# A change to a kernel

A Trainium2 kernel in raw Bass. Each change is traced through the code before it is run; then its result is given, and at the end why.

## The inputs

From the reference program:

~~~python
D_MODEL = 1024
BATCH = 1
SEQ = 512
DEPTH = 2
HEAD_DIM = 64
A_HEADS = 8
A_KV_HEADS = 2
A_GROUP = A_HEADS // A_KV_HEADS
A_WINDOW = 128
A_BLOCK = 128
A_BAND_BLOCKS = 3
B_HEADS = 8
GRID_W = 64
B_MAX_ROWS = 8
B_WIN_C = 16
B_QBLOCK_C = 16
B_KBAND_C = 32
FFN_HIDDEN = -(-8 * D_MODEL // (3 * 256)) * 256
ROPE_THETA = 10000.0
EPS = 1e-6
NEG = -1e30
A_Q_W = A_HEADS * HEAD_DIM
A_KV_W = A_KV_HEADS * HEAD_DIM
B_W = B_HEADS * HEAD_DIM
IN_WIDTHS = [A_Q_W, A_KV_W, A_KV_W, B_W, B_W, B_W, D_MODEL, D_MODEL]
IN_COLS = sum(IN_WIDTHS)
IN_SPLITS = np.cumsum(IN_WIDTHS)[:-1].tolist()
RET_HEADS = 4
RET_HEAD_DIM = 128
RET_WIDTH = RET_HEADS * RET_HEAD_DIM
RET_CHUNK = 128
ROPE_BASE = 10000.0
HGRN_HEADS = 4
HGRN_HEAD_DIM = 128
HGRN_WIDTH = HGRN_HEADS * HGRN_HEAD_DIM
HGRN_CHUNK = 32
CONV_WIDTH = 512
CONV_KERNEL = 31
N_BRANCH = 3
D_FF = 2816
FFN_CONV_KERNEL = 3
ALPHA = (2.0 * DEPTH) ** 0.25
BETA = (8.0 * DEPTH) ** -0.25
LN_EPS = 1e-5
D_IN = sum(IN_SEGMENTS)
def setup_inputs(seed=0):
    out = dict(first_inputs(seed))
    for name, value in second_inputs(seed + 1).items():
        if name != "x":
            out[name + "_2"] = value
    return out
def setup_inputs(seed=0):
    import zlib
    import numpy as np
    out = dict(_drawn_inputs(seed))
    spreads = {}
    factors = {'attn_norm_g': 2.806,
     'q_norm_a': 8.0,
     'k_norm_a': 8.0,
     'sink_a': 8.0,
     'q_norm_b': 6.513,
     'k_norm_b': 6.383,
     'conv_ln_g_2': 2.845,
     'conv_ln_b_2': 2.936}
    for name, (base, spread) in spreads.items():
        noise = np.random.default_rng([zlib.crc32(name.encode()), seed]).standard_normal(out[name].shape)
        drawn = base * np.exp(spread * noise) if base else spread * noise
        out[name] = __import__('jax').numpy.asarray(drawn.astype(out[name].dtype))
    for name, factor in factors.items():
        out[name] = (out[name] * factor).astype(out[name].dtype)
    return out
~~~

## The kernel

This version passes the check below. Parts that the changes do not touch are left out, as marked.

~~~python
# ... lines 1 to 3 stand in the diff
P = 128
SEQ = 512
TT = SEQ // P
D = 1024
DC = D // P
DEPTH = 2
PANEL = 2048
RAW_SLOTS = 3
HI_SLOTS = 2
EPS1 = 1e-6
EPS2 = 1e-5
NEG = -1e30
ALPHA = (2.0 * DEPTH) ** 0.25
FFN_CHUNKS = 22
FFN_PARTS = ((0, 8), (8, 8), (16, 6))
A_HEADS = 8
REL_ROW, REL_ROWS, REL_PAD = 31, 15, 16
# ... lines 21 to 37 left out
V2, NV2 = offsets(VEC2)
# ... lines 39 to 45 left out
    def mark(self, eng, *names):
        self.count[eng] += 1
        for name in names:
            assert name not in self.found, name
            self.found[name] = (eng, self.count[eng])
        return self.sems[eng], 1
    def after(self, *name):
        if self.known is None:
            return self.sems["pe"], 1
        eng, count = self.known[name]
        return self.sems[eng], count
class Ring:
    def __init__(self, n, first=0):
        self.n, self.first, self.i, self.owner, self.slot, self.prev = n, first, 0, {}, {}, {}
    def take(self, name):
        s = self.first + self.i % self.n
        self.i += 1
        assert name not in self.slot, name
        self.slot[name], self.prev[name] = s, self.owner.get(s)
        self.owner[s] = name
class Schedule:
    def __init__(self):
        self.items, self.loads, self.splits = [], [], 0
        self.wide, self.small, self.long = Ring(3, 0), Ring(4, 3), Ring(1, 7)
# ... lines 70 to 73 left out
    def add(self, *item):
        self.items.append(item)
# ... lines 76 to 87 left out
    def bias(self, l, h):
        self.loads.append(("bias", (l, h), 0, None))
    def ada_rows(self, l, j):
# ... lines 91 to 97 stand in the diff
        self.last_use[n] = cols[-1][1]
        if k_outer:
# ... lines 100 to 108 stand in the diff
        for i, (cc, job) in enumerate(cols):
            for k0 in range(0, nk, size):
                def piece(i=i, cc=cc, job=job, k0=k0):
# ... lines 112 to 121 left out
    def temp(self, ring, n, name):
        self.tmp.setdefault(ring, Ring(n)).take(name)
    def bank(self, job):
        return next(r.slot[job] for r in (self.wide, self.small, self.long) if job in r.slot)
# ... lines 126 to 138 left out
def rms_chunk(s, l, w, c):
    s.add("h", l, w, c)
    rms_sum(s, l, w, c)
# ... lines 142 to 144 left out
def schedule_one():
# ... lines 146 to 165 left out
    for l in range(DEPTH):
# ... lines 167 to 209 left out
        def gap(pieces=1):
# ... lines 211 to 295 left out
                bias_pair(g + 1)
# ... lines 297 to 303 stand in the diff
    return s
# ... lines 305 to 324 left out
def mixer_panels():
# ... lines 326 to 333 left out
    ahead = ret[0] + ret[1] + conv(0) + ret[2] + conv(1) + ret[3] + conv(2) + hgrn[0] + conv(3) + hgrn[1]
# ... lines 335 to 357 stand in the diff
            s.product(n, 8, 256, [(i, ("fg", l, c)) for i, c in enumerate(cs)], ("H", l, "ffn"), k_outer=(u0 + j == 0))
            n += 1
            if root and u0 + j == 0:
                root()
            between()
            for c in cs:
                s.temp("fs", 2, ("fs", l, c))
                s.temp("fa", 2, ("fa", l, c))
                s.temp("silu", 4, ("silu", l, c))
                s.add("evfg", l, c)
            if root:
                for c in cs:
                    s.add("gated", l, c)
            s.product(n, 8, 256, [(i, ("fu", l, c)) for i, c in enumerate(cs)], ("H", l, "ffn"))
            n += 1
            between()
            for c in cs:
# ... lines 375 to 396 stand in the diff
    ahead, behind = mixer_panels()
    narrow = {i: NARROW_WORDS for i in range(PANELS2 - 4, PANELS2)}
    narrow.update({i: PROJ_WORDS for i, p in enumerate(ahead + behind) if p[0] == "yp"})
# ... lines 400 to 405 stand in the diff
                s.temp("hf", 2, ("hf", l, "mix", k))
                s.add("h", l, "mix", k)
# ... lines 408 to 471 left out
        for i, (kind, a, b) in enumerate(ahead + behind):
# ... lines 473 to 492 left out
            else:
                cols, rhs, nk, then = [(j, ("yp", l, a, b + j)) for j in range(2)], ("Y", l, MIX_FROM[a]), 4, mixed
            if i == 0:
                s.product(n, nk, 256, cols, rhs, k_outer=True)
                for _, job in cols:
                    then(job)
            else:
                for piece in s.lazy_product(n, nk, 256, cols, rhs, then):
                    piece()
# ... lines 502 to 530 stand in the diff
    def __init__(self, nc, tag, at, end):
        self.nc, self.tag, self.at, self.end = nc, tag, at, end
    def put(self, name, shape, dtype=F32, size=4):
        words = int(np.prod(shape[1:]))
        t = self.nc.alloc_sbuf_tensor_at(f"{name}_{self.tag}", shape, dtype, offset=self.at)
        self.at += (words * size + 31) // 32 * 32
        assert self.at <= self.end, (name, self.at, self.end)
        return t
# ... lines 539 to 543 left out
    def again(self, start, end):
        return Map(self.nc, self.tag, start, end)
# ... lines 546 to 558 left out
class Common:
    def __init__(self, nc, tag, s, steps, keep, mem, landed):
        self.nc, self.tag, self.s, self.steps, self.keep, self.landed = nc, tag, s, steps, keep, landed
# ... lines 562 to 564 left out
        self.wlo = [over.put(f"wlo{i}", [P, PANEL], R32) for i in range(RAW_SLOTS)]
        self.whi = [mem.put(f"whi{i}", [P, PANEL], R32) for i in range(HI_SLOTS)]
        self.Hhi = mem.put("Hhi", [P, DC, SEQ], R32)
        self.Hlo = mem.put("Hlo", [P, DC, SEQ], R32)
    def reuse(self, eng, name):
        prev = self.s.before(name)
        if prev is not None:
            eng.wait_ge(*self.steps.after("free", prev))
    def load_panels(self, sp, weights, load_bias=None, load_cond=None, load_ada=None, load_x=None, load_masks=None):
        for kind, src, words, n in self.s.loads:
# ... lines 575 to 589 left out
    def split_hi(self, act, n, words):
# ... lines 591 to 593 left out
        self.nc.scalar.activation(self.whi[n % HI_SLOTS][:, 0:words], self.raw[n % RAW_SLOTS][:, 0:words],
                                  ACT.Copy).then_inc(*self.steps.mark("act", ("whi", n)))
    def split_lo(self, dve, n, words):
        dve.wait_ge(*self.steps.after("whi", n))
        self.nc.vector.tensor_tensor(self.wlo[n % RAW_SLOTS][:, 0:words], self.raw[n % RAW_SLOTS][:, 0:words],
                                     self.whi[n % HI_SLOTS][:, 0:words].bitcast(F32),
                                     ALU.subtract).then_inc(*self.steps.mark("dve", ("wlo", n)))
    def products(self, pe, seen, n, width, pieces, nk, rhs):
        whi = self.whi[n % HI_SLOTS][:, 0:PANEL].rearrange("p (k n) -> p k n", n=width)
        wlo = self.wlo[n % RAW_SLOTS][:, 0:PANEL].rearrange("p (k n) -> p k n", n=width)
        if ("w", n) not in seen:
# ... lines 605 to 633 stand in the diff
        return self.s.tmp[ring].slot[name]
    def root(self, act, dve, job, rs, scale, eps):
        nc, steps = self.nc, self.steps
        tile = self.rs[self.slot("rs", rs)][:]
        if act is not None:
            self.reuse(act, rs)
            act.wait_ge(*steps.after(*job))
            nc.scalar.activation(tile, self.out_of(job)[:], ACT.Sqrt, bias=self.keep.eps[eps][:, 0:1],
                                 scale=scale).then_inc(*steps.mark("act", ("root",) + rs, ("free", job)))
        if dve is not None:
            dve.wait_ge(*steps.after("root", *rs))
            nc.vector.reciprocal(tile, tile).then_inc(*steps.mark("dve", ("recip",) + rs))
        return tile
def gate_stage(k, act, l, br, c):
    s, steps = k.s, k.steps
    job, sg = ("gate", l, br, c), ("sg", l, br, c)
# ... lines 650 to 654 left out
    nc, steps = k.nc, k.steps
    job, sg, ym, mt = ("yp", l, br, c), ("sg", l, br, c), ("ym", l, c), ("mt", l, br, c)
# ... lines 657 to 660 left out
        dst, name = (y, ym) if br == 0 else (k.mt[k.slot("mt", mt)][:], mt)
# ... lines 662 to 675 left out
    nc, steps = k.nc, k.steps
# ... lines 677 to 683 left out
def build_tables(nc, dve, act, steps, name, pos_i, inv, tmp, cos, sin, known_pos):
# ... lines 685 to 696 left out
        for f, (turn, dst) in enumerate(((0.25, cos), (0.0, sin))):
# ... lines 698 to 721 left out
    if act is not None:
        for f, dst in enumerate((cos, sin)):
            act.wait_ge(*steps.after(name, f, 7))
            nc.scalar.activation(dst, rs[f % len(rs)], ACT.Sin).then_inc(*steps.mark("act", (name, f)))
class Keep:
    def __init__(self, nc, mem):
        self.X = mem.put("X", [P, DC, SEQ])
        self.mod = mem.put("mod", [P, DEPTH, 48])
# ... lines 730 to 744 stand in the diff
    with ExitStack() as ctx:
# ... lines 746 to 748 left out
        steps = Steps(sems, known)
# ... lines 750 to 755 left out
        mem = io["mem"]("b1")
        keep = io["keep"]
        k = Common(nc, "b1", s, steps, keep, mem, landed)
        k.bank = [ctx.enter_context(t) for t in psum_banks(nc, "b1")]
        bd64 = mem.put("bd64", [P, P])
        rot64 = mem.put("rot64", [P, P])
        vec = mem.put("vec", [P, DEPTH, NV1])
# ... lines 763 to 766 left out
        ulow = mem.at
        k.Uhi, k.Ulo = mem.put("Uhi", [P, DC, SEQ], R32), mem.put("Ulo", [P, DC, SEQ], R32)
        area = mem.at
        QA, KD, VA = mem.put("QA", [P, 4, SEQ]), mem.put("KD", [P, 2, SEQ]), mem.put("VA", [P, TT, P])
# ... lines 771 to 774 left out
        QB, KB, VB = mem.put("QB", [P, 4, SEQ]), mem.put("KB", [P, 4, SEQ]), mem.put("VB", [P, TT, 4 * P])
# ... lines 776 to 781 left out
        qa, RX, EQ = mem.put("qa", [P, SEQ]), mem.put("RX", [P, SEQ]), mem.put("EQ", [P, SEQ])
        k.rs = [qa, mem.put("rs", [P, SEQ])]
# ... lines 784 to 788 left out
        vf, k.sq = shared("vf", ulow + 3 * upper, 2), shared("sq", ulow + 3 * upper + upper // 2, 2)
        t1, t2 = shared("t1", sc_at, 2), shared("t2", sc_at + upper // 2, 1)[0]
        k.ym = shared("ym", area, 7) + [ym7]
        mm = mem.again(area_b, bm_at)
        k.Mhi, k.Mlo = mm.put("Mhi", [P, DC, SEQ], R32), mm.put("Mlo", [P, DC, SEQ], R32)
# ... lines 794 to 801 left out
        after, mark, slot, reuse = steps.after, steps.mark, k.slot, k.reuse
        X = keep.X
# ... lines 804 to 808 left out
        def vcol(l, name, c=0):
            j = V1[name] + c
            return vec[:, l, j:j + 1]
# ... lines 812 to 861 left out
                        nc.gpsimd.tensor_tensor(qa[:], qa[:], k.sq[slot("sq", ("sq", l, w, c))][:], ALU.add)\
# ... lines 863 to 892 left out
        def _(act):
# ... lines 894 to 900 left out
            for kind, *a in s.items:
# ... lines 902 to 909 left out
                elif kind == "ssq":
# ... lines 911 to 918 left out
                    nc.scalar.activation(dst, X[:, c], ACT.Square).then_inc(*mark("act", ("sq", l, w, c)))
                elif kind == "rstd":
                    l, w = a
                    act.wait_ge(*after("ss", l, w))
# ... lines 923 to 926 left out
                    nc.scalar.activation(RX[:], k.out_of(("ss", l, w))[:], ACT.Sqrt, bias=keep.eps[EPS1][:, 0:1],
                                         scale=1.0 / D).then_inc(*mark("act", ("norm", l, w), ("free", ("ss", l, w))))
                elif kind == "h":
                    l, w, c = a
                    if l > 0 or w == "ffn":
                        act.wait_ge(*after("x", l, w, c))
                    elif c % (DC // X_PARTS) == 0:
# ... lines 934 to 940 stand in the diff
                        continue
# ... lines 942 to 1011 left out
        def _(dve):
            dve.wait_ge(gain_landed, 16)
            for kind, *a in s.items:
# ... lines 1015 to 1023 left out
                elif kind == "rstd":
                    l, w = a
                    if w == "attn":
                        dve.wait_ge(*after("ss", l, w))
                        nc.vector.tensor_scalar(EQ[:], k.out_of(("ss", l, w))[:], EPS1 / D, EPS1 * EPS1, ALU.mult,
                                                ALU.add).then_inc(*mark("dve", ("eq", l)))
                    dve.wait_ge(*after("norm", l, w))
# ... lines 1031 to 1037 stand in the diff
                        .then_inc(*mark("dve", ("h", l, w, c)))
                elif kind == "evz":
# ... lines 1040 to 1066 left out
                    nc.vector.scalar_tensor_tensor(out=rs, in0=k.out_of(("ss", l, c))[:], scalar=1.0 / 64, in1=EQ[:],
                                                   op0=ALU.mult, op1=ALU.add)\
# ... lines 1069 to 1240 left out
                    nc.tensor.matmul(k.out_of(("ss", l, w))[:], keep.ones[:], qa[:], start=True, stop=True)\
# ... lines 1242 to 1246 left out
                    nc.tensor.matmul(k.out_of(("ss", l, c))[:], bd64[:], k.sq[slot("sq", ("sq", l, c))][:],
                                     start=True, stop=True).then_inc(*mark("pe", ("ss", l, c), ("free", ("sq", l, c))))
# ... lines 1249 to 1317 left out
def block_two(nc, io, known):
    from contextlib import ExitStack
    s = schedule_two()
    with ExitStack() as ctx:
# ... lines 1322 to 1324 left out
        steps = Steps(sems, known)
        landed = [sem(f"panel_landed{i}") for i in range(RAW_SLOTS)]
        const_landed, table_landed, out_landed = sem("const_landed"), sem("table_landed"), sem("out_landed")
        mem, keep, d, end = io["mem"]("b2"), io["keep"], io["dram"], io["end"]
        k = Common(nc, "b2", s, steps, keep, mem, landed)
        k.bank = [ctx.enter_context(t) for t in psum_banks(nc, "b2")]
# ... lines 1331 to 1336 stand in the diff
        ulo_at = mem.at
        k.Ulo = mem.put("Ulo", [P, 12, SEQ], R32)
        cos, sin = mem.put("cos", [P, SEQ]), mem.put("sin", [P, SEQ])
        area = mem.at
# ... lines 1341 to 1347 left out
        RQ, RK, VV, GG = ([mem.put(f"{n}{i}", [P, SEQ]) for i in range(2)] for n in ("RQ", "RK", "VV", "GG"))
# ... lines 1349 to 1353 left out
        k.sq = [mem.put(f"sq{i}", [P, SEQ]) for i in range(2)]
        k.rs = [mem.put(f"rs{i}", [P, SEQ]) for i in range(2)]
# ... lines 1356 to 1361 left out
        TL = mem.again(um.at - SEQ * 4, um.at).put("TL", [P, SEQ])
        hf = [mem.again(ulow + i * SEQ * 4, ulow + (i + 1) * SEQ * 4).put(f"hf{i}", [P, SEQ]) for i in range(2)]
# ... lines 1364 to 1369 stand in the diff
        fs, fa = ([ff.put(f"{n}{i}", [P, SEQ]) for i in range(2)] for n in ("fs", "fa"))
        silu = [ff.put(f"silu{i}", [P, SEQ]) for i in range(4)]
        fw, fv = ([ff.put(f"{n}{i}", [P, SEQ]) for i in range(2)] for n in ("fw", "fv"))
        tab = mem.again(past_tables, end)
        tab_tmp = [tab.put(f"tab{i}", [P, SEQ]) for i in range(3)]
        invt = tab.put("inv", [P, 1])
        after, mark, slot, reuse = steps.after, steps.mark, k.slot, k.reuse
        X, nv, act_e, ng, nt = keep.X, nc.vector, nc.scalar, nc.gpsimd, nc.tensor
# ... lines 1378 to 1380 left out
        def buf(name):
            return ring[name[0]][slot(name[0], name)][:]
        def vcol(l, name, c=0):
            j = V2[name] + c
# ... lines 1385 to 1390 stand in the diff
            return ap.rearrange("p (b two l) -> p b two l", two=2, l=L)
# ... lines 1392 to 1401 left out
        def _(sp):
# ... lines 1403 to 1405 left out
            for dst, src in loads:
                sp.dma_start(dst, src).then_inc(const_landed, 16)
            k.load_panels(sp, d["w2"])
            for c in range(DC):
                sp.wait_ge(*after("xn", DEPTH - 1, "ffn", c))
                sp.dma_start(d["out"][:, c], X[:, c]).then_inc(out_landed, 16)
            sp.wait_ge(out_landed, 16 * DC)
        @block.gpsimd
        def _(pool):
            for kind, *a in s.items:
# ... lines 1416 to 1425 stand in the diff
                                ("hf", l, w, c))
# ... lines 1427 to 1451 left out
        def _(act):
# ... lines 1453 to 1457 left out
            for kind, *a in s.items:
# ... lines 1459 to 1523 left out
                elif kind == "evmix":
                    if a[1:] == [2, 0]:
# ... lines 1526 to 1539 stand in the diff
                    act.wait_ge(*after(*job))
                    reuse(act, dst)
                    act_e.activation(buf(dst), k.out_of(job)[:], ACT.Identity, bias=vcol(l, "fconv_b", ch),
                                     scale=vcol(l, "fconv_w", 3 * ch + 2)).then_inc(*mark("act", dst))
                    if kind == "evfg":
                        act.wait_ge(*after("ft", l, "fa", c, 0))
                        reuse(act, ("fs", l, c))
                        act_e.activation(buf(("fs", l, c)), buf(dst), ACT.Sigmoid).then_inc(*mark("act", ("fs", l, c)))
# ... lines 1548 to 1552 left out
        def _(dve):
            dve.wait_ge(const_landed, 16 * NCONST2)
            nv.memset(lb[:, 0], 0.0).then_inc(*mark("dve", ("lb0",)))
            nv.memset(oml[:, 0], 1.0).then_inc(*mark("dve", ("oml0",)))
            j0, j1 = V2["lb0"], V2["lb1"]
            nv.tensor_tensor(lb[:, 1], vec[:, 0, j1:j1 + 4], vec[:, 0, j0:j0 + 4], ALU.subtract)\
# ... lines 1559 to 1564 stand in the diff
                if kind == "split":
# ... lines 1566 to 1578 stand in the diff
                    z, job, sg = k.out_of(("z", l, t, i))[:], ("z", l, t, i), ("st", l, t, i)
# ... lines 1580 to 1631 left out
                    nv.tensor_tensor(acc[:, c], acc[:, c], buf(("rs", l)), ALU.mult).then_inc(*mark("dve", *names))
# ... lines 1633 to 1743 left out
                elif kind == "evout" or kind == "evdown":
                    l, c = a[0], a[-1]
                    w, part = ("mix", 0) if kind == "evout" else ("ffn", a[1])
# ... lines 1747 to 1782 stand in the diff
                    y, z = buf(dst), k.out_of(job)
                    dve.wait_ge(*after(*dst))
                    for tap in (1, 0):
# ... lines 1786 to 1789 left out
                        dve.wait_ge(*after("ft", l, dst[0], c, tap))
                    if kind == "evfg":
                        reuse(dve, ("silu", l, c))
                        dve.wait_ge(*after("fs", l, c))
                        nv.tensor_tensor(buf(("silu", l, c)), y, buf(("fs", l, c)), ALU.mult)\
                            .then_inc(*mark("dve", ("silu", l, c), ("free", ("fs", l, c)), ("free", dst)))
# ... lines 1796 to 1801 left out
        def _(pe):
            pe.wait_ge(const_landed, 16 * NCONST2)
            seen = set()
            for kind, *a in s.items:
# ... lines 1806 to 1876 left out
                elif kind == "hpv":
# ... lines 1878 to 1887 left out
                    mm.then_inc(*mark("pe", job, ("free", ("at", l, b, h)), ("free", ("VV", l, b, h))))
                elif kind == "cmean":
                    l = a[0]
                    reuse(pe, job)
                    for c in range(4):
                        pe.wait_ge(*after("cv", l, c, CONV_K - 1))
                        mm = nt.matmul(k.out_of(job)[:], keep.ones[:], acc[:, c], start=(c == 0), stop=(c == 3))
                    mm.then_inc(*mark("pe", job))
                elif kind == "css":
                    l = a[0]
                    reuse(pe, job)
                    for c in range(4):
                        sq = ("sq", l, "c", c)
                        pe.wait_ge(*after(*sq))
# ... lines 1902 to 1918 stand in the diff
    ones = np.ones((P, P), np.float32)
    bd64 = np.kron(np.eye(2), np.ones((64, 64))).astype(np.float32)
    def rotation(half):
# ... lines 1922 to 1949 left out
    nk, width = (rows[1] - rows[0]) // P, P * len(cols)
    part = w[rows[0]:rows[1]].reshape(nk, P, -1, P)[:, :, list(cols)]
# ... lines 1952 to 1979 left out
        for kind, u, v in sum(mixer_panels(), []):
# ... lines 1981 to 2003 left out
    pad = np.zeros(REL_PAD, np.float32)
# ... lines 2005 to 2019 left out
    keep = Keep(nc, low)
# ... lines 2021 to 2036 left out
~~~

## The check

Each version is built for the chip and then run in the instruction-level simulator with its race detector on. The run must end, and the outputs must be finite and agree with the reference within bounds. A version can fail by a data race, a semaphore race, a deadlock, NaN or inf, wrong values, a read of memory that it has not written, or a refusal by the build. The simulator fills memory that was never written with NaN and refuses most reads of bytes that still belong to an earlier tile.

## Change 1, to the kernel above

~~~diff
--- before.py
+++ after.py
@@ -1,3 +1,4 @@
+import itertools
 import numpy as np
 import concourse.bass as bass
 from concourse import mybir
@@ -91,7 +92,7 @@
         if j == 0:
             self.loads.append(("cond", l, 0, None))
         self.loads.append(("ada", (l, j), 0, None))
-    def product(self, n, nk, width, cols, rhs, k_outer=False):
+    def product(self, n, nk, width, cols, rhs, k_outer=False, midway=None):
         self.begin(n)
         for _, job in cols:
             self.wide.take(job)
@@ -100,9 +101,12 @@
             steps = [(k, cc, job) for k in range(nk) for cc, job in cols]
         else:
             steps = [(k, cc, job) for cc, job in cols for k in range(nk)]
-        half = len(steps) // 4
-        self.add("mm", n, width, steps[:half], nk, rhs)
+        quarter, half = len(steps) // 4, len(steps) // 2
+        self.add("mm", n, width, steps[:quarter], nk, rhs)
         self.split_ahead(n + 1)
+        self.add("mm", n, width, steps[quarter:half], nk, rhs)
+        if midway:
+            midway()
         self.add("mm", n, width, steps[half:], nk, rhs)
     def lazy_product(self, n, nk, width, cols, rhs, then=None, size=4):
         self.last_use[n] = cols[-1][1]
@@ -297,7 +301,7 @@
         gap(len(todo))
         n = mix_pieces(s, todo, n, l, 1)
         gap(len(todo))
-        n = out_stages(s, n, l, lambda c: rms_chunk(s, l, "ffn", c), ada_panel, at_once=True)
+        n = out_stages(s, n, l, lambda c: rms_chunk(s, l, "ffn", c), ada_panel)
         n = ffn_stages(s, n, l, (lambda c: rms_chunk(s, l + 1, "attn", c)) if l + 1 < DEPTH else None, ada_panel,
                        root=lambda: rms_root(s, l, "ffn"))
         assert ada_done
@@ -335,23 +339,17 @@
     ahead += hgrn[2] + mixed(0, 0, (0,)) + hgrn[3] + mixed(0, 0, (1,)) + mixed(1, 0)
     return ahead, mixed(2, 0) + mixed(0, 1) + mixed(1, 1) + mixed(2, 1)
 MIX_FROM = (0, 8, 4)
-def out_stages(s, n, l, summed, between=lambda: None, at_once=False):
+def out_stages(s, n, l, column, between=lambda: None, halfway=None):
     for p in range(4):
-        s.product(n, 8, 256, [(j, ("out", l, 2 * p + j)) for j in range(2)], ("M", l), k_outer=(p == 0))
+        s.product(n, 8, 256, [(j, ("out", l, 2 * p + j)) for j in range(2)], ("M", l), k_outer=(p == 0),
+                  midway=halfway if p == 2 else None)
         n += 1
         between()
         for c in (2 * p, 2 * p + 1):
             s.add("evout", l, c)
-            if at_once:
-                summed(c)
-        for c in (2 * p - 2, 2 * p - 1):
-            if c >= 0 and not at_once:
-                summed(c)
-    if not at_once:
-        summed(6)
-        summed(7)
+            column(c)
     return n
-def ffn_stages(s, n, l, summed, between=lambda: None, root=None):
+def ffn_stages(s, n, l, column, between=lambda: None, root=None, halfway=None):
     for part, (u0, nu) in enumerate(FFN_PARTS):
         for j in range(nu // 2):
             cs = [u0 + 2 * j, u0 + 2 * j + 1]
@@ -375,22 +373,16 @@
                 s.temp("fw", 2, ("fw", l, c))
                 s.temp("fv", 2, ("fv", l, c))
                 s.add("evfu", l, part, c)
-        last = part == len(FFN_PARTS) - 1 and summed
+        last = part == len(FFN_PARTS) - 1
         for p in range(4):
             s.product(n, nu, 256, [(j, ("down", l, part, 2 * p + j)) for j in range(2)], ("U", l, part),
-                      k_outer=(p == 0))
+                      k_outer=(p == 0), midway=halfway if last and p == 2 else None)
             n += 1
             between()
             for c in (2 * p, 2 * p + 1):
                 s.add("evdown", l, part, c)
-                if last and root:
-                    summed(c)
-            for c in (2 * p - 2, 2 * p - 1):
-                if last and c >= 0 and not root:
-                    summed(c)
-        if last and not root:
-            summed(6)
-            summed(7)
+                if last and column:
+                    column(c)
     return n
 def schedule_two():
     s = Schedule()
@@ -400,6 +392,7 @@
     plan_panels(s, PANELS2, narrow)
     n = 0
     for l in range(DEPTH):
+        s.add("pad", l)
         if l == 0:
             s.add("tables", 0)
             for k in range(DC):
@@ -502,29 +495,37 @@
                     if i < len(ahead):
                         gap()
             n += 1
-        n = out_stages(s, n, l, lambda c: mean_sum(s, l, "mix", c))
+        n = out_stages(s, n, l, lambda c: ln_column(s, l, "mix", c), halfway=lambda: ln_half(s, l, "mix"))
         if l + 1 < DEPTH:
             s.add("tables", l + 1)
         layer_norm_stages(s, l, "mix", (l, "ffn"))
-        n = ffn_stages(s, n, l, lambda c: mean_sum(s, l, "ffn", c))
+        n = ffn_stages(s, n, l, lambda c: ln_column(s, l, "ffn", c), halfway=lambda: ln_half(s, l, "ffn"))
         layer_norm_stages(s, l, "ffn", (l + 1, "mix") if l + 1 < DEPTH else None)
     return s
-def mean_sum(s, l, w, c):
-    if c == 0:
-        s.small.take(("mn", l, w))
-    s.add("lnsum", l, w, c)
+def ln_half(s, l, w):
+    s.small.take(("mh", l, w))
+    s.add("lnhalf", l, w)
+SQUARED = (0, 1, 4, 2, 3, 5, 6)
+def ln_column(s, l, w, c):
+    for i in {4: (0, 1), 5: (2, 3)}.get(c, ()):
+        s.add("lnc", l, w, i)
+    for i in {4: (0, 1, 4), 5: (2, 3, 5), 6: (6,), 7: (7,)}.get(c, ()):
+        if i > 0:
+            s.temp("sq", 2, ("sq", l, w, i))
+        s.add("lnsq", l, w, i)
 def layer_norm_stages(s, l, w, after):
+    s.small.take(("mn", l, w))
     s.small.take(("ss", l, w))
+    s.temp("rs", 2, ("rs", l, w))
+    s.add("lnend", l, w)
     for k in range(DC):
-        s.temp("sq", 2, ("sq", l, w, k))
-        s.add("lnc", l, w, k)
-    s.temp("rs", 2, ("rs", l, w))
-    s.add("rstd", l, w)
-    for k in range(DC):
-        s.add("lnx", l, w, k)
         if after:
             s.temp("hf", 2, ("hf", *after, k))
-            s.add("h", *after, k)
+        s.add("lnx", l, w, k, after)
+        if after and k > 0:
+            s.add("lnlo", *after, k - 1)
+    if after:
+        s.add("lnlo", *after, DC - 1)
 def psum_banks(nc, tag):
     return [nc.psum_tensor(f"bank{b}_{tag}", [P, 512], F32) for b in range(8)]
 class Map:
@@ -605,29 +606,39 @@
             seen.add(("w", n))
             pe.wait_ge(*self.steps.after("whi", n))
             pe.wait_ge(*self.steps.after("wlo", n))
-        for k, cc, job in pieces:
-            xhi, xlo, ready = self.operand(rhs, k)
-            if k == 0:
-                self.reuse(pe, job)
-            if ready not in seen:
-                seen.add(ready)
-                pe.wait_ge(*self.steps.after(*ready))
-            out = self.bank[self.s.bank(job)][:]
-            cols = slice(cc * P, (cc + 1) * P)
-            self.nc.tensor.matmul(out, whi[:, k, cols], xhi, start=(k == 0), stop=False)
-            self.nc.tensor.matmul(out, whi[:, k, cols], xlo, start=False, stop=False)
-            mm = self.nc.tensor.matmul(out, wlo[:, k, cols], xhi, start=False, stop=(k == nk - 1))
-            if k == nk - 1:
-                mm.then_inc(*self.steps.mark("pe", job))
+        for k, group in itertools.groupby(pieces, key=lambda p: p[0]):
+            group = list(group)
+            xhi, xlo, hi_ready, lo_ready = self.operand(rhs, k)
+            if hi_ready not in seen:
+                seen.add(hi_ready)
+                pe.wait_ge(*self.steps.after(*hi_ready))
+            for _, cc, job in group:
+                if k == 0:
+                    self.reuse(pe, job)
+                out, cols = self.bank[self.s.bank(job)][:], slice(cc * P, (cc + 1) * P)
+                self.nc.tensor.matmul(out, whi[:, k, cols], xhi, start=(k == 0), stop=False)
+                self.nc.tensor.matmul(out, wlo[:, k, cols], xhi, start=False, stop=False)
+            if lo_ready not in seen:
+                seen.add(lo_ready)
+                pe.wait_ge(*self.steps.after(*lo_ready))
+            for _, cc, job in group:
+                out, cols = self.bank[self.s.bank(job)][:], slice(cc * P, (cc + 1) * P)
+                mm = self.nc.tensor.matmul(out, whi[:, k, cols], xlo, start=False, stop=(k == nk - 1))
+                if k == nk - 1:
+                    mm.then_inc(*self.steps.mark("pe", job))
     def operand(self, rhs, k):
         if rhs[0] == "H":
-            return self.Hhi[:, k], self.Hlo[:, k], ("h",) + rhs[1:] + (k,)
+            name = ("h",) + rhs[1:] + (k,)
+            return self.Hhi[:, k], self.Hlo[:, k], ("hi",) + name, name
         if rhs[0] == "Y":
             c = rhs[2] + k
-            return self.Uhi[:, c], self.Ulo[:, c], ("y", rhs[1], c, "split")
+            name = ("y", rhs[1], c, "split")
+            return self.Uhi[:, c], self.Ulo[:, c], name, name
         if rhs[0] == "M":
-            return self.Mhi[:, k], self.Mlo[:, k], ("m", rhs[1], k)
-        return self.Uhi[:, k], self.Ulo[:, k], ("u", rhs[1], FFN_PARTS[rhs[2]][0] + k)
+            name = ("m", rhs[1], k)
+            return self.Mhi[:, k], self.Mlo[:, k], ("hi",) + name, name
+        name = ("u", rhs[1], FFN_PARTS[rhs[2]][0] + k)
+        return self.Uhi[:, k], self.Ulo[:, k], ("hi",) + name, name
     def out_of(self, job):
         return self.bank[self.s.bank(job)]
     def slot(self, ring, name):
@@ -730,15 +741,6 @@
         self.ident = mem.put("ident", [P, P])
         self.ones = mem.put("ones", [P, P])
         self.eps = {EPS1: mem.put("eps1", [P, 1]), EPS2: mem.put("eps2", [P, 1])}
-def square_sum(k, pe, l, w, c):
-    steps = k.steps
-    sq, job = ("sq", l, w, c), ("ss", l, w)
-    if c == 0:
-        k.reuse(pe, job)
-    pe.wait_ge(*steps.after(*sq))
-    names = [("free", sq)] + ([job] if c == DC - 1 else [])
-    k.nc.tensor.matmul(k.out_of(job)[:], k.keep.ones[:], k.sq[k.slot("sq", sq)][:], start=(c == 0), stop=(c == DC - 1),
-                       skip_group_check=True).then_inc(*steps.mark("pe", *names))
 def block_one(nc, io, known, banks=None):
     from contextlib import ExitStack
     s = schedule_one()
@@ -934,7 +936,7 @@
                         act.wait_ge(x_landed[c * X_PARTS // DC], 16)
                     nc.scalar.activation(k.Hhi[:, c], X[:, c], ACT.Identity,
                                          scale=vcol(l, "attn_g" if w == "attn" else "ffn_g", c))\
-                        .then_inc(*mark("act", ("hhi", l, w, c)))
+                        .then_inc(*mark("act", ("hi", "h", l, w, c)))
                 elif kind == "evz":
                     l, c = a
                     if c == 5 or c >= 14:
@@ -1031,7 +1033,7 @@
                     nc.vector.reciprocal(RX[:], RX[:]).then_inc(*mark("dve", ("rnorm", l, w)))
                 elif kind == "h":
                     l, w, c = a
-                    dve.wait_ge(*after("hhi", l, w, c))
+                    dve.wait_ge(*after("hi", "h", l, w, c))
                     nc.vector.scalar_tensor_tensor(
                         out=k.Hlo[:, c], in0=X[:, c], scalar=vcol(l, "attn_g" if w == "attn" else "ffn_g", c),
                         in1=k.Hhi[:, c].bitcast(F32), op0=ALU.mult, op1=ALU.subtract)\
@@ -1331,6 +1333,7 @@
         rot128 = mem.put("rot128", [P, P])
         vec = mem.put("vec", [P, DEPTH, NV2])
         lb, oml = mem.put("lb", [P, DEPTH, 4]), mem.put("oml", [P, DEPTH, 4])
+        coef = mem.put("coef", [P, 3, 4, 8])
         ulow = mem.at
         k.Uhi = mem.put("Uhi", [P, 12, SEQ], R32)
         mem.at += 512
@@ -1364,6 +1367,9 @@
         PAD = CONV_K - 1
         Up = mem.again(ulow + 8 * SEQ * 4, ulo_at).put("Up", [P, 4, PAD + SEQ])
         acc = mem.again(ulo_at + 8 * SEQ * 4, area).put("acc", [P, 4, SEQ])
+        lnb = mem.again(ulow + 8 * SEQ * 4, ulo_at)
+        qa, xa, sx, m2 = (lnb.put(n, [P, SEQ]) for n in ("qa", "xa", "sx", "m2"))
+        msb = mem.again(ulo_at + 8 * SEQ * 4, area).put("msb", [P, SEQ])
         mm_ = mem.again(past_tables, end)
         k.Mhi, k.Mlo = mm_.put("Mhi", [P, DC, SEQ], R32), mm_.put("Mlo", [P, DC, SEQ], R32)
         ff = mem.again(past_tables, end)
@@ -1385,6 +1391,9 @@
             return vec[:, l, j:j + 1]
         def modcol(l, j):
             return keep.mod[:, l, j:j + 1]
+        NORMS = {(0, "mix"): (0, "ln1", 0, 24), (0, "ffn"): (1, "ln2", 1, 0), (1, "mix"): (2, "ln1", 1, 24)}
+        def normed(l, w, part, c):
+            return coef[:, NORMS[l, w][0], part, c:c + 1]
         def tile(t, n=1):
             return slice(t * P, (t + n) * P)
         def halves(ap, L):
@@ -1416,10 +1425,41 @@
                 if kind == "tables":
                     l = a[0]
                     if l > 0:
-                        pool.wait_ge(*after("x", l - 1, "mix", DC - 1))
+                        pool.wait_ge(*after("xc", l - 1, "mix", DC - 1))
                         pool.dma_start(decay[:], d["decay"]).then_inc(table_landed, 16)
                     pool.dma_start(level[:], d["level"]).then_inc(table_landed, 16)
+                elif kind == "pad":
+                    l = a[0]
+                    if l > 0:
+                        pool.wait_ge(*after("xr", l - 1, "ffn", DC - 1))
                     ng.memset(Up[:, :, 0:PAD], 0.0).then_inc(*mark("pool", ("pad", l)))
+                elif kind in ("evout", "evdown") and 1 <= a[-1] <= 3 and (kind == "evout" or a[1] == len(FFN_PARTS) - 1):
+                    l, w, c = a[0], "mix" if kind == "evout" else "ffn", a[-1]
+                    pool.wait_ge(*after("x", l, w, c))
+                    if c > 1:
+                        pool.wait_ge(*after("sx", l, w, c - 1))
+                    ng.tensor_tensor(sx[:], X[:, 0] if c == 1 else sx[:], X[:, c], ALU.add)\
+                        .then_inc(*mark("pool", ("sx", l, w, c)))
+                elif kind == "lnsq" and a[2] not in (0, 7):
+                    l, w, c = a
+                    i = SQUARED.index(c)
+                    pool.wait_ge(*after("sq", l, w, c))
+                    if i == 1:
+                        pool.wait_ge(*after("sq", l, w, 0))
+                    else:
+                        pool.wait_ge(*after("qa", l, w, SQUARED[i - 1]))
+                    ng.tensor_tensor(qa[:], qa[:], k.sq[slot("sq", ("sq", l, w, c))][:], ALU.add)\
+                        .then_inc(*mark("pool", ("qa", l, w, c), ("free", ("sq", l, w, c))))
+                    if c >= 5:
+                        if c == 6:
+                            pool.wait_ge(*after("xa", l, w, 5))
+                        ng.tensor_tensor(xa[:], X[:, 4] if c == 5 else xa[:], X[:, c], ALU.add)\
+                            .then_inc(*mark("pool", ("xa", l, w, c)))
+                elif kind == "lnend":
+                    l, w = a
+                    pool.wait_ge(*after("ms", l, w))
+                    for c in range(1, DC):
+                        ng.tensor_tensor(X[:, c], X[:, c], msb[:], ALU.subtract).then_inc(*mark("pool", ("xm", l, w, c)))
                 elif kind == "h":
                     l, w, c = a
                     split_stage(k, pool, "pool", buf(("hf", l, w, c)), k.Hhi[:, c], k.Hlo[:, c], None, ("h", l, w, c),
@@ -1526,14 +1566,34 @@
                         for c in (7, 11):
                             act.wait_ge(*after("y", a[0], c, "split"))
                     mix_stage(k, act, "act", a[0], a[1], 2, a[2])
-                elif kind == "lnc":
+                elif kind == "lnsq":
                     l, w, c = a
-                    reuse(act, ("sq", l, w, c))
+                    dst = qa[:] if c == 0 else buf(("sq", l, w, c))
+                    if c > 0:
+                        reuse(act, ("sq", l, w, c))
                     act.wait_ge(*after("xc", l, w, c))
-                    act_e.activation(buf(("sq", l, w, c)), X[:, c], ACT.Square).then_inc(*mark("act", ("sq", l, w, c)))
-                elif kind == "rstd":
+                    act_e.activation(dst, X[:, c], ACT.Square).then_inc(*mark("act", ("sq", l, w, c)))
+                elif kind == "lnend":
                     l, w = a
-                    k.root(act, None, ("ss", l, w), ("rs", l, w), 1.0 / D, EPS2)
+                    mn, rs = k.out_of(("mn", l, w))[:], ("rs", l, w)
+                    act.wait_ge(*after("mn", l, w))
+                    act_e.activation(m2[:], mn, ACT.Square, scale=1.0 / D).then_inc(*mark("act", ("m2", l, w)))
+                    act_e.activation(msb[:], mn, ACT.Copy, scale=1.0 / D).then_inc(*mark("act", ("ms", l, w), ("free", ("mn", l, w))))
+                    act.wait_ge(*after("var", l, w))
+                    act_e.activation(buf(rs), buf(rs), ACT.Sqrt, bias=keep.eps[EPS2][:, 0:1])\
+                        .then_inc(*mark("act", ("root", l, w)))
+                elif kind == "lnx":
+                    l, w, c, to = a
+                    act.wait_ge(*after("xr", l, w, c))
+                    if to:
+                        act_e.activation(k.Hhi[:, c], X[:, c], ACT.Identity, bias=normed(l, w, 1, c),
+                                         scale=normed(l, w, 0, c)).then_inc(*mark("act", ("hi", "h", *to, c)))
+                        reuse(act, ("hf", *to, c))
+                        act_e.activation(buf(("hf", *to, c)), X[:, c], ACT.Identity, bias=normed(l, w, 1, c),
+                                         scale=normed(l, w, 0, c)).then_inc(*mark("act", ("hf", *to, c)))
+                    else:
+                        act_e.activation(X[:, c], X[:, c], ACT.Identity, bias=vcol(l, "ln2_b", c),
+                                         scale=vcol(l, "ln2_g", c)).then_inc(*mark("act", ("xn", l, w, c)))
                 elif kind == "evfg" or kind == "evfu":
                     l, c = a[0], a[-1]
                     job, dst, ch = (("fg", l, c), ("fa", l, c), c) if kind == "evfg" else (("fu", l, c), ("fw", l, c), 22 + c)
@@ -1559,6 +1619,15 @@
                 .then_inc(*mark("dve", ("lbd0",)))
             nv.tensor_tensor(oml[:, 1], vec[:, 0, j1:j1 + 4], vec[:, 0, j0:j0 + 4], ALU.subtract)\
                 .then_inc(*mark("dve", ("lbdiff",)))
+            for (l, w), (j, ln, to, m) in NORMS.items():
+                g, b = (vec[:, l, V2[ln + x]:V2[ln + x] + 8] for x in ("_g", "_b"))
+                scale, shift = keep.mod[:, to, m + 8:m + 16], keep.mod[:, to, m:m + 8]
+                nv.tensor_tensor(coef[:, j, 0], g, scale, ALU.mult).then_inc(*mark("dve", ("coef", j, 0)))
+                nv.tensor_tensor(coef[:, j, 1], b, scale, ALU.mult).then_inc(*mark("dve", ("coef", j, 1)))
+                nv.tensor_scalar(coef[:, j, 2], g, ALPHA, None, ALU.mult).then_inc(*mark("dve", ("coef", j, 2)))
+                nv.tensor_scalar(coef[:, j, 3], b, ALPHA, None, ALU.mult).then_inc(*mark("dve", ("coef", j, 3)))
+                dve.wait_ge(*after("coef", j, 1))
+                nv.tensor_tensor(coef[:, j, 1], coef[:, j, 1], shift, ALU.add).then_inc(*mark("dve", ("coef", j, 4)))
             build_tables(nc, dve, None, steps, "tab2", pos_i[:], invt[:, 0:1], [t[:] for t in tab_tmp], cos[:], sin[:],
                          (const_landed, 16 * NCONST2))
             for kind, *a in s.items:
@@ -1566,13 +1635,8 @@
                     k.split_lo(dve, *a)
                 elif kind == "h":
                     l, w, c = a
-                    m = 0 if w == "mix" else 24
                     reuse(dve, ("hf", l, w, c))
-                    if w == "ffn":
-                        dve.wait_ge(*after("xn", l, "mix", c))
-                    elif l > 0:
-                        dve.wait_ge(*after("xn", l - 1, "ffn", c))
-                    nv.tensor_scalar(buf(("hf", l, w, c)), X[:, c], modcol(l, m + 8 + c), modcol(l, m + c), ALU.mult,
+                    nv.tensor_scalar(buf(("hf", l, w, c)), X[:, c], modcol(l, 8 + c), modcol(l, c), ALU.mult,
                                      ALU.add).then_inc(*mark("dve", ("hf", l, w, c)))
                 elif kind == "evp":
                     l, t, i = a
@@ -1747,36 +1811,61 @@
                     job = ("out", l, c) if kind == "evout" else ("down", l, part, c)
                     last = kind == "evout" or part == len(FFN_PARTS) - 1
                     g = modcol(l, (16 if w == "mix" else 40) + c)
+                    ready = ("xp", l, part - 1, c)
                     if part == 0:
-                        nv.tensor_scalar(X[:, c], X[:, c], ALPHA, None, ALU.mult).then_inc(*mark("dve", ("xa", l, w, c)))
-                        dve.wait_ge(*after("xa", l, w, c))
-                    else:
-                        dve.wait_ge(*after("xp", l, part - 1, c))
+                        ready = ("scaled", l, w, c)
+                        if l == 0 and w == "mix":
+                            nv.tensor_scalar(X[:, c], X[:, c], ALPHA, None, ALU.mult).then_inc(*mark("dve", ready))
+                        else:
+                            by = (l, "mix") if w == "ffn" else (l - 1, "ffn")
+                            nv.tensor_scalar(X[:, c], X[:, c], normed(*by, 2, c), normed(*by, 3, c), ALU.mult, ALU.add)\
+                                .then_inc(*mark("dve", ready))
+                    name, names = ("xp", l, part, c), []
+                    if last and c < 4:
+                        name = ("x", l, w, c)
+                    elif last:
+                        dve.wait_ge(*after(*ready))
+                        dve.wait_ge(*after("mh", l, w))
+                        ready = ("xs", l, w, c)
+                        names = [("free", ("mh", l, w))] if c == DC - 1 else []
+                        nv.scalar_tensor_tensor(out=X[:, c], in0=k.out_of(("mh", l, w))[:], scalar=-2.0 / D, in1=X[:, c],
+                                                op0=ALU.mult, op1=ALU.add).then_inc(*mark("dve", ready, *names))
+                        name = ("xc", l, w, c)
+                    dve.wait_ge(*after(*ready))
                     dve.wait_ge(*after(*job))
                     nv.scalar_tensor_tensor(out=X[:, c], in0=k.out_of(job)[:], scalar=g, in1=X[:, c], op0=ALU.mult,
-                                            op1=ALU.add)\
-                        .then_inc(*mark("dve", ("x", l, w, c) if last else ("xp", l, part, c), ("free", job)))
+                                            op1=ALU.add).then_inc(*mark("dve", name, ("free", job)))
                 elif kind == "lnc":
                     l, w, c = a
-                    job = ("mn", l, w)
                     if c == 0:
-                        dve.wait_ge(*after(*job))
-                    names = [("xc", l, w, c)] + ([("free", job)] if c == DC - 1 else [])
-                    nv.scalar_tensor_tensor(out=X[:, c], in0=k.out_of(job)[:], scalar=-1.0 / D, in1=X[:, c],
-                                            op0=ALU.mult, op1=ALU.add).then_inc(*mark("dve", *names))
-                elif kind == "rstd":
+                        dve.wait_ge(*after("sx", l, w, 3))
+                    nv.scalar_tensor_tensor(out=X[:, c], in0=k.out_of(("mh", l, w))[:], scalar=-2.0 / D, in1=X[:, c],
+                                            op0=ALU.mult, op1=ALU.add).then_inc(*mark("dve", ("xc", l, w, c)))
+                elif kind == "lnend":
                     l, w = a
-                    k.root(None, dve, ("ss", l, w), ("rs", l, w), 1.0 / D, EPS2)
+                    rs = ("rs", l, w)
+                    reuse(dve, rs)
+                    dve.wait_ge(*after("m2", l, w))
+                    dve.wait_ge(*after("ss", l, w))
+                    nv.scalar_tensor_tensor(out=buf(rs), in0=k.out_of(("ss", l, w))[:], scalar=1.0 / D, in1=m2[:],
+                                            op0=ALU.mult, op1=ALU.subtract)\
+                        .then_inc(*mark("dve", ("var", l, w), ("free", ("ss", l, w))))
+                    dve.wait_ge(*after("ms", l, w))
+                    nv.tensor_tensor(X[:, 0], X[:, 0], msb[:], ALU.subtract).then_inc(*mark("dve", ("xm", l, w, 0)))
+                    dve.wait_ge(*after("root", l, w))
+                    nv.reciprocal(buf(rs), buf(rs)).then_inc(*mark("dve", ("recip", l, w)))
                 elif kind == "lnx":
-                    l, w, c = a
-                    ln = "ln1" if w == "mix" else "ln2"
+                    l, w, c, to = a
                     if c == 0:
-                        dve.wait_ge(*after("recip", "rs", l, w))
+                        dve.wait_ge(*after("recip", l, w))
+                    dve.wait_ge(*after("xm", l, w, c))
                     names = [("xr", l, w, c)] + ([("free", ("rs", l, w))] if c == DC - 1 else [])
                     nv.tensor_tensor(X[:, c], X[:, c], buf(("rs", l, w)), ALU.mult).then_inc(*mark("dve", *names))
-                    dve.wait_ge(*after("xr", l, w, c))
-                    nv.tensor_scalar(X[:, c], X[:, c], vcol(l, ln + "_g", c), vcol(l, ln + "_b", c), ALU.mult, ALU.add)\
-                        .then_inc(*mark("dve", ("xn", l, w, c)))
+                elif kind == "lnlo":
+                    l, w, c = a
+                    dve.wait_ge(*after("hf", l, w, c))
+                    nv.tensor_tensor(k.Hlo[:, c], buf(("hf", l, w, c)), k.Hhi[:, c].bitcast(F32), ALU.subtract)\
+                        .then_inc(*mark("dve", ("h", l, w, c), ("free", ("hf", l, w, c))))
                 elif kind == "evfg" or kind == "evfu":
                     l, c = a[0], a[-1]
                     job, dst, ch = (("fg", l, c), ("fa", l, c), c) if kind == "evfg" else (("fu", l, c), ("fw", l, c), 22 + c)
@@ -1902,17 +1991,26 @@
                         names = [("free", sq)] + ([job] if c == 3 else [])
                         nt.matmul(k.out_of(job)[:], keep.ones[:], buf(sq), start=(c == 0), stop=(c == 3))\
                             .then_inc(*mark("pe", *names))
-                elif kind == "lnsum":
-                    l, w, c = a
-                    out = ("mn", l, w)
-                    if c == 0:
-                        reuse(pe, out)
-                    pe.wait_ge(*after("x", l, w, c))
-                    mm = nt.matmul(k.out_of(out)[:], keep.ones[:], X[:, c], start=(c == 0), stop=(c == DC - 1))
-                    if c == DC - 1:
-                        mm.then_inc(*mark("pe", out))
-                elif kind == "lnc":
-                    square_sum(k, pe, *a)
+                elif kind == "lnhalf":
+                    l, w = a
+                    reuse(pe, ("mh", l, w))
+                    pe.wait_ge(*after("sx", l, w, 3))
+                    nt.matmul(k.out_of(("mh", l, w))[:], keep.ones[:], sx[:], start=True, stop=True)\
+                        .then_inc(*mark("pe", ("mh", l, w)))
+                elif kind == "lnend":
+                    l, w = a
+                    mn, ss = ("mn", l, w), ("ss", l, w)
+                    reuse(pe, mn)
+                    reuse(pe, ss)
+                    pe.wait_ge(*after("xa", l, w, 6))
+                    nt.matmul(k.out_of(mn)[:], keep.ones[:], xa[:], start=True, stop=False, skip_group_check=True)
+                    nt.matmul(k.out_of(ss)[:], keep.ones[:], qa[:], start=True, stop=False, skip_group_check=True)
+                    pe.wait_ge(*after("xc", l, w, 7))
+                    nt.matmul(k.out_of(mn)[:], keep.ones[:], X[:, 7], start=False, stop=True, skip_group_check=True)\
+                        .then_inc(*mark("pe", mn))
+                    pe.wait_ge(*after("sq", l, w, 7))
+                    nt.matmul(k.out_of(ss)[:], keep.ones[:], buf(("sq", l, w, 7)), start=False, stop=True,
+                              skip_group_check=True).then_inc(*mark("pe", ss, ("free", ("sq", l, w, 7))))
     return steps.found
 def constants():
     ident = np.eye(P, dtype=np.float32)
~~~

### Trace

1. Hunks in order.
   - `itertools` import. `product` gains `midway` and cuts its steps at a quarter and a half.
   - `out_stages` and `ffn_stages` call `column(c)` at once and pass `halfway` at p == 2.
   - A `pad` item replaces the memset inside `tables`.
   - `ln_half`, `ln_column` and a new `layer_norm_stages` use jobs mh, mn, ss (small ring, banks 3 to 6) and temps sq, rs, hf.
   - `products` runs both hi-operand matmuls, then the lo one; `operand` gives two ready names.
   - `square_sum` goes; block one renames `hhi` to `("hi","h",...)`.
   - New SBUF: coef, qa, xa, sx, m2, msb.
   - Pool, act, DVE and PE get new norm code; DVE fills coef and scales the residual from it.

2. Block one schedule. The old call had `at_once=True`, so each `evout` was followed by `summed(c)`, as now. The FFN call has `root`, so each last `evdown` was followed by `summed(c)`; `if last and column` keeps that. `split_ahead(n + 1)` still follows the first quarter. Nothing moves there.

3. `products` grouping. With k_outer and nk=6 there are 12 steps: quarter 3, half 6. The slice [0:3] is (0,c0),(0,c1),(1,c0); the next starts at (1,c1). Each bank still sees start at k=0 first and `stop` at k=nk-1 on the xlo matmul, which carries the increment. Without k_outer, k runs 0..7 then 0..7, so no two columns merge. Two open groups sit in different wide banks, and one group's start clears only its own bank.

4. Do the hi names exist? `("hi","h",...)` is marked by act in block one and in `lnx`. For "m" and "u", and for layer 0 "mix" h, the marks lie in `mix_stage`/`split_stage`, whose deciding lines are left out. The rename of `hhi` fits that naming, but it stays unseen. The lo name is waited before any xlo read by `if lo_ready not in seen`.

5. Half mean. For p=2, nk=8: steps[:8] are all of job 4, so `lnhalf` sits between jobs 4 and 5. PE waits `("sx",l,w,3)`. Pool makes sx at c=1,2,3 after `("x",l,w,c)`, c=2 and c=3 with a wait on the former sx; c=1 reads X[:,0], whose x precedes x(1) on the DVE count. DVE reaches evout 1..3 before this product's items, so could PE wait for itself? Out 3 completed in product p=1, and no cycle forms. With nk=6 the half is 6 steps, again exactly one job.

6. Arithmetic. c >= 4: X gets -2/D*mh, then g*out. c < 4: `lnc` subtracts the same. The first four chunks then sum to zero, so mn needs only X4..X7: `xa` is X4+X5+X6, and PE adds X[:,7]. Squares: act writes sq0 to qa, Pool adds 1,4,2,3,5,6 (SQUARED order), and PE adds 7; that is eight. The variance is ss/D - (mn/D)^2. It matches the two-pass form.

7. Item order. At c=4: lnc 0,1, lnsq 0,1,4. At c=5: lnc 2,3, lnsq 2,3,5. Then 6, 7. Pool's i==1 waits sq 0 and sq 1; c=4 waits qa(1), c=2 waits qa(4), c=5 waits qa(3). The sq ring has two slots: act's `reuse` waits Pool's free for 1..6, and PE frees 7. GpSimd cores are not ordered between Pool instructions by themselves, and the Trainium skill's GPSIMD reference asks for a wait where one reads partitions that a different core wrote; qa, sx and xa chains each carry a wait.

8. Does `lnc` overwrite X while Pool reads it? `dve.wait_ge(*after("sx", l, w, 3))` at c=0 covers all four reads. xm writes of X1..X7 wait ms: act's ms follows every Square in its queue and waits mn, which covers PE's X[:,7] read and, through `after("xa", l, w, 6)`, Pool's reads. DVE's xm 0 waits ms too. xr waits xm and recip.

9. Overlays. Uhi chunks 8 to 11 plus 512 bytes make 8704 bytes; qa, xa, sx, m2 take 8192. msb is 2048 at Ulo chunk 8. FFN uses chunks 0 to 7 only. In the mixer the yp products read 8..11, but PE runs them before out 1, and sx waits x(1) behind it. Up's pad would clobber them if early: `pad` for l=1 waits `("xr",0,"ffn",7)`, past recip, root, var and ss, so qa, xa, sx and m2 are all read. Next-layer acc writes depend on h, itself past every xm read of msb.

10. hf lies on Uhi 0 and 1. Act writes it after xr, past the ss matmul and so past the down products. The two-slot reuse waits lnlo's free; the order lnx 0, lnx 1, lnlo 0, lnx 2 lets DVE free slot 0 before it needs anything of lnx 2. The first u write needs an fu job, which waited on h chunk 7. Hhi and Hlo overwrite operands whose PE reads precede ss.

11. Residual. X now holds the normalised value without gain. `("scaled",...)` overwrites X with no wait of its own. Can act still be reading X[:,c] for Hhi or hf? All eight `lnlo` on DVE waited `("hf",...,c)`, the later of act's two reads. That wait also proves xr and the early coef writes complete. by=(l,"mix") or (l-1,"ffn") picks indices 0, 1, 2 correctly: alpha*(x*g+b). Coef 0 is g*scale, 1 is b*scale+shift, with `wait_ge(*after("coef", j, 1))` before the in-place add. Mod columns 24/32 and 0/8 match the old ones.

12. Banks. Prior owners are freed: mh at DVE c=7, after lnc 2,3 at c=5; mn by ms; ss by var. mh, mn, ss take consecutive slots of four, so PE's two open groups lie in different banks. Six takes per layer instead of four rotate the layer 1 slots by two; every mixer job's free mark cannot be seen. One PSUM input per DVE op holds, and Pool has no PSUM operand.

13. Removed names. `("x",...,7)` is gone, and `tables` now waits xc(7), the same final accumulation. xn remains only for layer 1 ffn, marked by act, which the output DMA waits on. The l=0 h path on DVE needs neither removed wait. coef adds 384 bytes; the total cannot be formed.

14. Weighing. No printed line yields a fault. The riskiest new access is the scaled overwrite of X, closed by lnlo's wait on hf; next is the pad over sx and qa, closed by the wait on xr. Residual risk is in the unseen hi marks, ring frees and the space total. The forecast is that the version should pass.

Verdict before the run: it passes the check (chance of passing: 82 in 100).

### Result

The version passed the check. It also gave the right result on a Trainium2 chip.

## Why change 1 passed

A near version failed with a data race:

~~~text
PsumBankConflict: PSUM bank conflict (core 0): DVE READ(bank6_b2) and the earlier Activation READ(bank6_b2) both use PSUM bank 6, partitions 0-31, and nothing orders them: the earlier instruction is Activation instruction #915 and engine DVE is only synchronized with Activation instructions through #914.
Prior Instruction I-14982 : ACT Activation out=[dt.float32@msb_b2_13611_set:[[512, 128], [1, 512]]] in=[dt.float32@bank6_b2_set:[[512, 128], [1, 512]], 0, 0.0009765625, 0] func=ActivationFunctionType.Copy  update:S[act_steps_2]++1
[cut]
~~~

From that version to this one:

~~~diff
--- before.py
+++ after.py
@@ -1579,5 +1579,5 @@
                     act.wait_ge(*after("mn", l, w))
                     act_e.activation(m2[:], mn, ACT.Square, scale=1.0 / D).then_inc(*mark("act", ("m2", l, w)))
-                    act_e.activation(msb[:], mn, ACT.Copy, scale=1.0 / D).then_inc(*mark("act", ("ms", l, w)))
+                    act_e.activation(msb[:], mn, ACT.Copy, scale=1.0 / D).then_inc(*mark("act", ("ms", l, w), ("free", ("mn", l, w))))
                     act.wait_ge(*after("var", l, w))
                     act_e.activation(buf(rs), buf(rs), ACT.Sqrt, bias=keep.eps[EPS2][:, 0:1])\
@@ -1844,5 +1844,5 @@
                 elif kind == "lnend":
                     l, w = a
-                    rs, mn = ("rs", l, w), ("mn", l, w)
+                    rs = ("rs", l, w)
                     reuse(dve, rs)
                     dve.wait_ge(*after("m2", l, w))
@@ -1851,6 +1851,6 @@
                                             op0=ALU.mult, op1=ALU.subtract)\
                         .then_inc(*mark("dve", ("var", l, w), ("free", ("ss", l, w))))
-                    nv.scalar_tensor_tensor(out=X[:, 0], in0=k.out_of(mn)[:], scalar=-1.0 / D, in1=X[:, 0],
-                                            op0=ALU.mult, op1=ALU.add).then_inc(*mark("dve", ("xm", l, w, 0), ("free", mn)))
+                    dve.wait_ge(*after("ms", l, w))
+                    nv.tensor_tensor(X[:, 0], X[:, 0], msb[:], ALU.subtract).then_inc(*mark("dve", ("xm", l, w, 0)))
                     dve.wait_ge(*after("root", l, w))
                     nv.reciprocal(buf(rs), buf(rs)).then_inc(*mark("dve", ("recip", l, w)))
~~~

The easiest place to break is `lnend`. Activation reads the `mn` bank twice, for `m2` and then for `msb`, while DVE works in the same stage and needs the mean for `X[:, 0]`.

In the near version DVE took that mean straight from PSUM with `in0=k.out_of(mn)[:]`. Its last Activation wait there was `after("m2", l, w)`. The message names the later read: Activation #915, the Copy into `msb_b2` from `bank6_b2`, while DVE was synchronised only through #914, which is likely the `m2` Square. The wait for `ss` orders PE, not the Copy.

The deciding rule is in the message and in the Trainium skill's PSUM page: two different engines may not be in one bank and quadrant at once, and reads against reads count.

Here `dve.wait_ge(*after("ms", l, w))` puts DVE behind the Copy, and the subtraction reads `msb[:]` from SBUF. DVE no longer touches the `mn` bank at all. Activation is its last reader, so `("free", ("mn", l, w))` moves to the Copy's mark, and a later job's `reuse` waits for both Activation reads. DVE's neighbouring PSUM read, of `ss`, is in another bank, since `mn` and `ss` are taken one after the other in the four-slot small ring.

The trace in hindsight. The forecast was right. Step 8 came nearest, with "DVE's xm 0 waits ms too", but used that wait for the overwrite of X. Step 12 noted that `mn` is freed by `ms` and that the open groups lie in different banks, but never asked whether Activation and DVE read one bank together. Step 14 therefore ranked the scaled overwrite and the pad as riskiest, not the `mn` bank. The pass settles the doubts left open on hidden lines: the hi marks of step 4, the ring frees of step 12 and the space total of step 13. Steps 4, 12 and 13 said that they rested on left-out lines.

To carry over. When a change lets two engines use one PSUM result, list every reader of that bank, reads against reads included, and check that each reader on another engine waits for the last earlier read, not only for the producing matmul or the first read.
